# A change to a kernel

A Trainium2 kernel in raw Bass. Each change is traced through the code before it is run; then its result is given, and at the end why.

## The inputs

From the reference program:

~~~python
D_MODEL = 1024
BATCH = 1
SEQ = 256
DEPTH = 1
N_MIXERS = 4
NORM_EPS = 1e-6
GLA_HEADS = 4
GLA_DK = D_MODEL // 2
GLA_DV = D_MODEL
GLA_RANK = 16
GLA_TAU = 16.0
GLA_CHUNK = 64
GLA_IN = 2 * GLA_DK + 2 * GLA_DV + GLA_RANK
RWKV_HEAD = 64
RWKV_HEADS = D_MODEL // RWKV_HEAD
RWKV_DECAY_RANK = 64
RWKV_A_RANK = 64
RWKV_GATE_RANK = 128
RWKV_GN_EPS = 64e-5
RWKV_SHIFT_MIXES = 6
SB_HEADS = 16
SB_HEAD_DIM = D_MODEL // SB_HEADS
SB_BLOCK = 128
ML_HEADS = 4
ML_DK = D_MODEL // 2
ML_DV = D_MODEL
ML_CHUNK = 64
ML_IN = 2 * ML_DK + 2 * ML_DV + 2 * ML_HEADS
FFN_DIM = 2816
CONV_WIDTH = 3
ATT_HEADS = 8
ATT_HEAD_DIM = 128
KV_LATENT = 256
IDX_HEADS = 8
IDX_DIM = 64
TOPK_MAX = 256
Q_BLOCK = 128
ATT_SCALE = ATT_HEAD_DIM ** -0.5
INDEX_SCALE = (IDX_HEADS ** -0.5) * (IDX_DIM ** -0.5)
DN_HEADS = 8
DN_DK = 128
DN_DV = 128
CONV_WIDTH_2 = 4
CHUNK = 64
N_GROUPS = 4
EXPERTS_PER_GROUP = 8
N_EXPERTS = N_GROUPS * EXPERTS_PER_GROUP
EXPERT_TOPK = 2
EXPERT_FF = 512
MOE_BLOCK = 128
def setup_inputs(seed=0):
    out = dict(first_inputs(seed))
    for name, value in second_inputs(seed + 1).items():
        if name != "x":
            out[name + "_2"] = value
    return out
def setup_inputs(seed=0):
    import zlib
    import numpy as np
    out = dict(_drawn_inputs(seed))
    spreads = {}
    factors = {'l0_gla_out_norm': 2.958,
     'l0_norm2': 2.858,
     'l0_ffn_conv_b': 2.822,
     'b_ada_2': 3.515,
     'kv_norm_g_2': 7.494,
     'dn_norm_g_2': 31.643}
    for name, (base, spread) in spreads.items():
        noise = np.random.default_rng([zlib.crc32(name.encode()), seed]).standard_normal(out[name].shape)
        drawn = base * np.exp(spread * noise) if base else spread * noise
        out[name] = jnp.asarray(drawn.astype(out[name].dtype))
    for name, factor in factors.items():
        out[name] = (out[name] * factor).astype(out[name].dtype)
    return out
~~~

## The kernel

This version passes the check below. Parts that the changes do not touch are left out, as marked.

~~~python
from contextlib import ExitStack
import numpy as np
import concourse.bass as bass
from concourse import mybir
F32 = mybir.dt.float32
I32 = mybir.dt.int32
ALU = mybir.AluOpType
ACT = mybir.ActivationFunctionType
AX_X = mybir.AxisListType.X
P = 128
T = 256
NT = T // P
D = 1024
KD = D // P
HALF = 512
# ... lines 16 to 21 left out
FT = FF // P
# ... lines 23 to 30 left out
NH, NDK = 8, 128
# ... lines 32 to 40 left out
def constant_table():
# ... lines 42 to 64 left out
    parts.append(("first", np.broadcast_to(np.arange(8, 0, -1)[None, :], (P, 8))))
    at = 0
    for name, part in parts:
        CONSTS[name] = (at, part.shape[1])
        at += part.shape[1]
    return np.ascontiguousarray(np.concatenate([x[1].astype(np.float32) for x in parts], axis=1))
CONST_TABLE = constant_table()
NCONST = CONST_TABLE.shape[1]
COLS = {}
# ... lines 74 to 78 left out
def build_program(nc, I, out):
    ctx = ExitStack()
    with ctx:
        def sb(name, shape):
            return ctx.enter_context(nc.sbuf_tensor(name, shape, F32))
        S = {}
# ... lines 85 to 88 left out
        main = sb("main", [P, 24 * U])
# ... lines 90 to 92 left out
        ps = ctx.enter_context(nc.psum_tensor("ps", [P, 8, HALF], F32))
        def unit(i, a=0, b=U):
            return main[:, i * U + a:i * U + b]
# ... lines 96 to 107 left out
        def bank(b, n=1):
            return ps[:, b:b + n, :].rearrange("p b c -> p (b c)")
# ... lines 110 to 114 left out
        sem(*[f"ring{i}_loaded" for i in range(RING)], "chunk_done")
        def chunk(n):
            return main[:, (RING0 + 2 * (n % RING)) * U:(RING0 + 2 * (n % RING) + 2) * U]
        def chunk8(n):
            return chunk(n).rearrange("p (k c) -> p k c", k=KD)
        def wide(w, a, n=HALF):
            return w[:, a:a + n].rearrange("(k p) c -> p k c", p=P)
        CHUNKS = []
        def add_chunk(src, k=KD, n=HALF):
            CHUNKS.append((src, k, n))
            return len(CHUNKS) - 1
        w_gla = I["l0_gla_w_in"]
        C_GLA = [add_chunk(wide(w_gla, HALF * i)) for i in range(6)]
        C_GLA_OUT = [add_chunk(wide(I["l0_gla_w_out"], HALF * i)) for i in range(2)]
        N_FIRST = len(CHUNKS)
        w_in = I["w_in_2"].rearrange("b d n -> (b d) n")
        def latent(w):
            return w.rearrange("b h (c p) d -> p (b h c) d", p=P)
        C_CKV = add_chunk(wide(w_in, 1024, LAT), n=LAT)
        C_KW = add_chunk(wide(w_in, 1792, 72), n=72)
        C_QI = add_chunk(wide(w_in, 1280))
        C_QA = [add_chunk(wide(w_in, 0))]
        C_QA.append(add_chunk(wide(w_in, HALF)))
        C_UK = add_chunk(latent(I["w_uk_2"]), k=16, n=P)
# ... lines 139 to 146 stand in the diff
        C_WO = [add_chunk(wide(I["w_out_2"].rearrange("b d n -> (b d) n"), HALF * i)) for i in range(2)]
        N_SECOND = len(CHUNKS)
        def ring_wait(pe, n):
            pe.wait_ge(S[f"ring{n % RING}_loaded"], 16 * (n // RING + 1))
        def load_ring(sp, n):
            if n >= RING:
                sp.wait_ge(S["chunk_done"], n - RING + 1)
            src, k, c = CHUNKS[n]
            dst = chunk(n)[:, 0:k * c].rearrange("p (k c) -> p k c", k=k)
            sp.dma_start(dst, src).then_inc(S[f"ring{n % RING}_loaded"], 16)
# ... lines 157 to 168 left out
        sq = unit(9)
        w_alow = unit(12, 0, KD * GRANK).rearrange("p (k r) -> p k r", k=KD)
        w_aup, b_alpha = main[0:GRANK, 12 * U + 512:12 * U + 1024], main[0:1, 12 * U + 1024:12 * U + 1536]
        alT = main[0:GRANK, 12 * U + 1536:12 * U + 1792]
        ss, rstd = small[:, 0:16], small[:, 16:32]
        up_w = [unit(12 + s).rearrange("p (k g c) -> p k g c", k=KD, g=2) for s in range(2)]
# ... lines 175 to 180 left out
        ada_w = main[:, 10 * U:12 * U].rearrange("p (k c) -> p k c", k=KD)
# ... lines 182 to 184 left out
        h1T = cols8(2)
        qaT, khT, vh, yaT = cols8(3), cols8(4), rows2(5), cols8(6)
# ... lines 187 to 198 left out
        mixed = cols8(1)
# ... lines 200 to 203 left out
        g_in, beta, soft_g = small[:, 160:176], small[:, 176:192], small[:, 192:208]
# ... lines 205 to 207 left out
        rq, rk = cols8(7), cols8(8)
# ... lines 209 to 214 left out
        dstate, vnew = unit(9, 0, 1024).rearrange("p (h c) -> p h c", h=NH), unit(9, 1024).rearrange("p (h c) -> p h c", h=NH)
# ... lines 216 to 221 left out
        eps_col = small[:, 298:299]
        gate_w, up2_w, down2_w = ([unit(12 + 6 * s + 2 * m, 0, 2 * U) for s in range(2)] for m in range(3))
        h2T = cols8(2)
        w_route = unit(3, 0, KD * (NG + NE)).rearrange("p (k c) -> p k c", k=KD)
        xsel = [unit(6, T * i, T * (i + 1)).rearrange("p (k s) -> p k s", k=KD) for i in range(2)]
# ... lines 227 to 238 left out
        gmax, gsum, top1, top2, ratio, gat1, gat2, first = (unit(5, 320 + 2 * i, 322 + 2 * i) for i in range(8))
        spread = unit(5, 384, 448).rearrange("p (j g i) -> p j g i", j=NT, g=NG)
        chosen, gates_e, rank = (unit(5, 448 + 64 * i, 512 + 64 * i) for i in range(3))
        zero_row = main[0:1, 5 * U + 1024:5 * U + 1152]
        ln_g2, ln_b2 = unit(8, 0, 1024), unit(8, 1024)
        gt_row2 = unit(10, 0, 1024)
        STEPS = {}
        for group, steps in (
            ("gate_sums", (("alow_done", 1), ("alpha_done", 1), ("cum_done", 1))),
            ("gla_inputs", (("alow_copied", 1), ("logs_ready", 1), ("end_diff", 1), ("q_ready", 1), ("k_ready", 2))),
# ... lines 249 to 255 stand in the diff
            for step_name, n in steps:
                STEPS[step_name] = (group, before)
                before += n
        def made(step_name):
            return S[STEPS[step_name][0]]
        def after(step_name, n):
            group, before = STEPS[step_name]
            return S[group], before + n
        sem("x_loaded", "consts_loaded", "cols_loaded", "alpha_loaded", "dve_step", "act_step",
            "rows_scaled", "square_summed", "root_taken", "turned", "turned_copied", "norm_var")
# ... lines 266 to 269 left out
        sem("up0_loaded", "up1_loaded", "down0_loaded", "down1_loaded", "up_done", "down_done", "conv_tap",
            "conv_part", "conv_ready", "gate_sig", "hm_ready", "x2_ready", "fnorm_loaded", "x3_ready", "stored")
        sem("ada_loaded", "ada_done", "mod_ready", "cond_ready", "mod_plus", "x_turned", "h1_ready", "ckv_ready", "ckv_turned", "ckvT_ready",
            "kidx_ready", "widx_ready", "qidx_ready", "rel_done", "rel_ready", "rel_used", "qatt_ready", "kh_ready", "vh_ready",
            "conv2_tap", "conv2_ready", "act_silu2", "att_scores", "att_masked", "att_max",
            "att_exp", "att_prob", "att_turned", "att_probT", "att_pv", "ya_ready", "gate_a_ready", "mixed_a_ready")
        sem("rows_small_loaded",
# ... lines 277 to 283 stand in the diff
        block = ctx.enter_context(nc.Block())
        @block.sync
        def _(sp):
            sp.dma_start(x, I["x"].rearrange("b (j p) d -> p (b j) d", p=P)).then_inc(S["x_loaded"], 16)
            sp.dma_start(consts[:], I["consts"]).then_inc(S["consts_loaded"], 16)
            sp.dma_start(cols[:], I["cols"]).then_inc(S["cols_loaded"], 16)
            with nc.allow_non_contiguous_dma(reason="64-byte rows of the low-rank projection"):
# ... lines 291 to 293 left out
            sp.dma_start(dt_row, I["dt_bias_2"].broadcast_to([P, NH])).then_inc(S["rows_small_loaded"], 16)
            sp.dma_start(alog_row, I["a_log_2"].broadcast_to([P, NH])).then_inc(S["rows_small_loaded"], 16)
# ... lines 296 to 329 left out
            sp.wait_ge(S["dn_o"], 4)
            sp.dma_start(ln_g, I["ln_g_2"][:, 0, :].broadcast_to([P, D])).then_inc(S["ln_gb_loaded"], 16)
            sp.dma_start(ln_b, I["ln_b_2"][:, 0, :].broadcast_to([P, D])).then_inc(S["ln_gb_loaded"], 16)
# ... lines 333 to 337 left out
            def load_matrix(e, s, m):
                w, name, k = ((gate_w, "w_gate_2", KD), (up2_w, "w_up_2", KD), (down2_w, "w_down_2", 4))[m]
# ... lines 340 to 343 left out
            sp.wait_ge(S["chunk_done"], N_SECOND - 3)
            load_matrix(1, 1, 1)
            sp.wait_ge(S["chunk_done"], N_SECOND - 2)
            load_matrix(1, 1, 2)
            sp.wait_ge(S["mixed_ready"], 2)
            load_matrix(0, 0, 0)
            sp.wait_ge(S["chunk_done"], N_SECOND - 1)
            load_matrix(0, 0, 2)
            sp.wait_ge(S["chunk_done"], N_SECOND)
            load_matrix(1, 1, 0)
            def load_expert(e, s, done):
                sp.wait_ge(S["expert_done"], done)
# ... lines 356 to 365 left out
        def _(pe):
            def turn_rows(src, banks, done):
                for j in range(NT):
                    for kk in range(2):
                        for q in range(4):
                            m = pe.transpose(ps[:, banks[2 * j + kk], q * P:(q + 1) * P],
                                             src[:, j, (4 * kk + q) * P:(4 * kk + q + 1) * P], ident)
                        m.then_inc(S[done] if done in S else made(done), 1)
            def project_cols(n, banks, lhs=None, first=0, tiles=4, act=None):
                for m4 in range(tiles):
                    for k in range(KD):
                        m = pe.matmul(ps[:, banks[m4 // 2], (m4 % 2) * T:(m4 % 2) * T + T],
                                      chunk8(n)[:, k, m4 * P:(m4 + 1) * P], act[:, k, :], start=(k == 0), stop=(k == KD - 1))
                m.then_inc(S["chunk_done"], 1)
            def project_rows(n, banks, act):
                for j in range(NT):
                    for k in range(KD):
                        m = pe.matmul(ps[:, banks[j], :], act[:, k, j * P:(j + 1) * P], chunk8(n)[:, k, :],
                                      start=(k == 0), stop=(k == KD - 1))
                m.then_inc(S["chunk_done"], 1)
# ... lines 386 to 390 left out
            for k in range(KD):
                m = pe.matmul(ps[0:GRANK, 4, 0:T], w_alow[:, k, :], hT[:, k, :], start=(k == 0), stop=(k == KD - 1))
            m.then_inc(made("alow_done"), 1)
            ring_wait(pe, 0)
            project_cols(0, (0, 1), act=hT)
# ... lines 396 to 400 left out
            ring_wait(pe, 1)
            project_cols(1, (2, 3), act=hT)
# ... lines 403 to 407 left out
            ring_wait(pe, 2)
            project_rows(2, (4, 7), hT)
            ring_wait(pe, 3)
            pe.wait_ge(*after("q_ready", 1))
            project_rows(3, (0, 1), hT)
            ring_wait(pe, 4)
            pe.wait_ge(S["v_copied"], 2)
            project_rows(4, (4, 7), hT)
            ring_wait(pe, 5)
# ... lines 417 to 461 left out
            ring_wait(pe, 6)
            project_rows(6, (2, 4), yT)
            ring_wait(pe, 7)
# ... lines 465 to 471 left out
            def ff_up(i, s, free):
# ... lines 473 to 475 left out
                for g in range(2):
                    for k in range(KD):
                        m = pe.matmul(ps[:, 4 + s, g * T:(g + 1) * T], up_w[s][:, k, g, :], hT[:, k, :],
                                      start=(k == 0), stop=(k == KD - 1))
                m.then_inc(S["up_done"], 1)
            def ff_down(done, loaded, s, last=False):
                pe.wait_ge(S["hm_ready"], done)
# ... lines 483 to 488 left out
            def ada(loaded):
                pe.wait_ge(S["ada_loaded"], loaded)
                for k in range(KD):
                    for q in range(4):
                        m = pe.matmul(ps[q * 32:(q + 1) * 32, 6, 0:P], cond[:, k:k + 1].broadcast_to([P, 32]),
                                      ada_w[:, k, q * P:(q + 1) * P], start=(k == 0), stop=(k == KD - 1))
# ... lines 495 to 516 left out
            def turn_k(src, done):
                for k in range(KD):
                    for j in range(NT):
                        m = pe.transpose(ps[:, 4 + k // 2, (k % 2) * T + j * P:(k % 2) * T + (j + 1) * P], src[:, j, k * P:(k + 1) * P], ident)
                    if k % 2:
                        m.then_inc(S[done] if done in S else made(done), 1)
# ... lines 523 to 527 left out
            ring_wait(pe, C_CKV)
            for j in range(NT):
                for k in range(KD):
                    m = pe.matmul(ps[:, 0, j * LAT:(j + 1) * LAT], h1T[:, k, j * P:(j + 1) * P],
                                  chunk(C_CKV)[:, k * LAT:(k + 1) * LAT], start=(k == 0), stop=(k == KD - 1))
            m.then_inc(S["chunk_done"], 1)
            ring_wait(pe, C_KW)
            kw = chunk(C_KW)[:, 0:KD * 72].rearrange("p (k c) -> p k c", k=KD)
            for k in range(KD):
                pe.matmul(ps[0:IDH, 1, 0:T], kw[:, k, 0:IDH], h1T[:, k, :], start=(k == 0), stop=(k == KD - 1))
            for j in range(NT):
                for k in range(KD):
                    m = pe.matmul(ps[:, 2, j * IH:(j + 1) * IH], h1T[:, k, j * P:(j + 1) * P], kw[:, k, IDH:72],
                                  start=(k == 0), stop=(k == KD - 1))
            m.then_inc(S["chunk_done"], 1)
            ring_wait(pe, C_QI)
            project_cols(C_QI, (4, 5), act=h1T)
# ... lines 545 to 553 left out
            ring_wait(pe, C_QA[0])
            pe.wait_ge(S["widx_ready"], 1)
            project_cols(C_QA[0], (2, 3), act=h1T)
# ... lines 557 to 563 left out
            ring_wait(pe, C_QA[1])
            pe.wait_ge(S["qatt_ready"], 1)
            project_cols(C_QA[1], (2, 3), act=h1T)
            ring_wait(pe, C_UK)
# ... lines 568 to 573 left out
            m.then_inc(S["chunk_done"], 1)
            ring_wait(pe, C_UV)
# ... lines 576 to 579 left out
                    for c in range(2):
                        m = pe.matmul(ps[:, 2 * j + half, :], ckvT[:, c, j * P:(j + 1) * P], uv[:, c, 4 * half:4 * half + 4, :], start=(c == 0), stop=(c == 1))
            m.then_inc(S["chunk_done"], 1)
            pe.wait_ge(S["rel_ready"], 8)
            for i in range(6):
                ring_wait(pe, C_QKVD[i])
                if i >= 2:
# ... lines 587 to 593 stand in the diff
                if n >= 1:
                    pe.wait_ge(S["att_masked"], n)
                for i in range(4):
                    h, w = 4 * g + i, P * (j + 1)
                    m = pe.matmul(ps[:, i // 2, (i % 2) * T:(i % 2) * T + w], qaT[:, h, j * P:(j + 1) * P], khT[:, h, 0:w], start=True, stop=True)
                m.then_inc(S["att_scores"], 1)
            def att_out(n):
                j, g = GROUPS[n]
                pe.wait_ge(S["att_prob"], n + 1)
                if n >= 1:
                    pe.wait_ge(S["att_probT"], n)
                for i in range(4):
                    for s in range(j + 1):
# ... lines 607 to 612 stand in the diff
                    h = 4 * g + i
                    for s in range(j + 1):
                        m = pe.matmul(ps[:, 2 + n % 2, i * P:(i + 1) * P], vh[:, s, h * P:(h + 1) * P], probT[n % 2][:, i, s, :],
# ... lines 616 to 641 stand in the diff
                    pe.wait_ge(*after("ab_y", 1))
# ... lines 643 to 654 stand in the diff
                                  g_in[:, j * 8 + h:j * 8 + h + 1].broadcast_to([P, P]), const("upto"), start=True, stop=True)
            m.then_inc(made("GB_done"), 1)
            pe.wait_ge(*after("gcols_ready", 1))
            for h in range(NH):
                for j in range(NT):
                    m = pe.matmul(ps[:, h // 2, (h % 2) * T + j * P:(h % 2) * T + (j + 1) * P],
                                  beta[:, j * 8 + h:j * 8 + h + 1].broadcast_to([P, P]), ident, start=True, stop=True)
# ... lines 662 to 669 left out
            pe.wait_ge(*after("eGB_ready", 1))
# ... lines 671 to 674 left out
            for j in range(NT):
                for h in range(NH):
# ... lines 677 to 679 left out
            for j in range(NT):
                for h in range(NH):
# ... lines 682 to 684 left out
            for i in range(2):
                ring_wait(pe, C_Z[i])
                project_rows(C_Z[i], (4 + i, 6 + i), h1T)
# ... lines 688 to 711 left out
            def dn_heads(f):
                for h in range(NH):
                    m = f(h)
                return m
            for j in range(NT):
# ... lines 717 to 720 left out
                for half in range(2):
                    c, r = 2 * j + half, half * CH
                    ob = 2 if j == 0 else 6
                    def part(b0, h):
                        return ps[r:r + CH, b0 + h // 4, (h % 4) * P:(h % 4 + 1) * P]
# ... lines 726 to 739 left out
                    dn_heads(lambda h: pe.matmul(part(ob, h), qkT[r:r + CH, 2 * h + j, r:r + CH], vnew[r:r + CH, h, :],
                                                 start=(c == 0 and h % 4 == 0), stop=True, skip_group_check=True)).then_inc(S["dn_o"], 1)
            for i, banks in enumerate(((0, 1), (4, 5))):
                ring_wait(pe, C_GD[i])
                project_cols(C_GD[i], banks, act=h1T)
# ... lines 745 to 748 left out
            for i, banks in enumerate(((2, 3), (6, 7))):
                ring_wait(pe, C_BRD[i])
                project_cols(C_BRD[i], banks, act=ydT)
            pe.wait_ge(S["mixed_ready"], 1)
            for k in range(KD):
                m = pe.matmul(ps[:, 2 + k // 4, (k % 4) * P:(k % 4 + 1) * P], mod[:, 16 + k:17 + k].broadcast_to([P, P]), ident, start=True, stop=True)
            m.then_inc(S["gt_done"], 1)
            pe.wait_ge(S["mixed_ready"], 2)
            for i, banks in enumerate(((0, 4), (1, 5))):
                ring_wait(pe, C_WO[i])
                project_rows(C_WO[i], banks, mixed)
            pe.wait_ge(S["x4_ready"], 2)
# ... lines 761 to 766 left out
            for j in range(NT):
                for k in range(KD):
                    m = pe.matmul(ps[:, 4, j * 36:(j + 1) * 36], h2T[:, k, j * P:(j + 1) * P], w_route[:, k, :], start=(k == 0), stop=(k == KD - 1))
# ... lines 770 to 795 left out
            def turn_selection(src, selected):
                pe.wait_ge(S["selg_ready"], selected)
                for j in range(NT):
                    m = pe.transpose(ps[:, 6, j * P:(j + 1) * P], src[:, j, :], ident)
# ... lines 800 to 810 left out
            def gate_up(s, n):
                pe.wait_ge(S["xs_ready"], n)
                for k in range(KD):
                    for q in range(4):
                        w = (gate_w, up2_w)[q // 2][s].rearrange("p (k c) -> p k c", k=KD)[:, k, (q % 2) * T:(q % 2 + 1) * T]
                        m = pe.matmul(ps[q * SLOTS:(q + 1) * SLOTS, 5, 0:T], xsel[s][:, k, :], w, start=(k == 0), stop=(k == KD - 1))
# ... lines 817 to 871 left out
                pe_expert(NE - 4 + g, g, (NE // 4 - 1) * 96 + (g // 2 + 1) * 48, ahead=(g < 3))
            turn_selection(selg4, pe.snap(blocks) + 2)
            place(y4, pe.snap(blocks))
            pe.drain().then_inc(S["experts_summed"], 1)
            for k in range(KD):
                m = pe.matmul(ps[:, 4 + k // 4, (k % 4) * P:(k % 4 + 1) * P], mod[:, 40 + k:41 + k].broadcast_to([P, P]), ident, start=True, stop=True)
            m.then_inc(S["gt_done"], 1)
        @block.scalar
        def _(act):
            steps = [0]
            def add_squares(srcs, first=0):
                for i, src in enumerate(srcs, first):
                    act.activation(sq[:, i * src.shape[-1]:(i + 1) * src.shape[-1]], src, ACT.Square, accum_out=ss[:, i:i + 1]).then_inc(S["square_summed"], 1)
            def take_root(r, n):
                act.wait_ge(S["norm_var"], r + 1)
                act.activation(rstd[:, 0:n], rstd[:, 0:n], ACT.Sqrt).then_inc(S["root_taken"], 1)
            def norm_root(r, srcs, n):
                add_squares(srcs)
                take_root(r, n)
            def centred_root(n):
                for j in range(NT):
                    act.wait_ge(S["ln_in"], NT * n + j + 1)
                    act.activation(lnt[:, j, :], x[:, j, :], ACT.Copy, accum_out=lsum[:, j:j + 1]).then_inc(S["ln_sum"], 1)
                for j in range(NT):
                    act.wait_ge(S["ln_mean"], NT * n + j + 1)
                    act.activation(lnt[:, j, :], x[:, j, :], ACT.Square, bias=lsum[:, j:j + 1], accum_out=ss[:, j:j + 1]).then_inc(S["square_summed"], 1)
                take_root(6 + n, NT)
# ... lines 899 to 902 left out
            act.activation(soft, z, ACT.Abs).then_inc(S["act_step"], 1)
            act.wait_ge(S["act_step"], 1)
            act.activation(soft, soft, ACT.Exp, scale=-1.0).then_inc(S["act_step"], 1)
            act.wait_ge(S["act_step"], 2)
            act.activation(soft, soft, ACT.Ln, bias=1.0).then_inc(made("alpha_soft"), 1)
# ... lines 908 to 915 left out
            for half, banks in ((0, (4, 7)), (1, (0, 1))):
                act.wait_ge(S["chunk_done"], 3 + half)
                for j in range(NT):
                    act.activation(v_rows[:, j, half * HALF:(half + 1) * HALF], bank(banks[j]), ACT.Copy).then_inc(S["v_copied"], 1)
            for half, banks in ((0, (4, 7)), (1, (2, 3))):
                act.wait_ge(S["chunk_done"], 5 + half)
# ... lines 922 to 933 left out
            def ff_taps(done, s, i):
                act.wait_ge(S["up_done"], done + 1)
                for g in range(2):
                    act.activation(conv[s][:, g, :], ps[:, 4 + s, g * T:(g + 1) * T], ACT.Identity,
                                   scale=cols[:, bass.ds(COLS["conv_w"][0] + 2 * 2 * FT + g * FT + i, 1)],
                                   bias=cols[:, bass.ds(COLS["conv_b"][0] + g * FT + i, 1)]).then_inc(S["conv_tap"], 1)
                act.wait_ge(S["conv_ready"], done + 1)
# ... lines 941 to 950 left out
            for k in range(4):
                act.wait_ge(S["x_turned"], k // 2 + 1)
                act.activation(h1T[:, k, :], ps[:, 4 + k // 2, (k % 2) * T:(k % 2 + 1) * T], ACT.Identity, scale=mod[:, 8 + k:9 + k], bias=mod[:, k:k + 1]).then_inc(S["h1_ready"], 1)
            act.wait_ge(S["chunk_done"], C_CKV + 1)
            norm_root(4, [ps[:, 0, j * LAT:(j + 1) * LAT] for j in range(NT)], NT)
            act.wait_ge(S["chunk_done"], C_KW + 1)
            act.activation(kiT[IDH:P, :], ps[0:IDH, 1, 0:T], ACT.Copy).then_inc(S["kidx_ready"], 1)
            act.wait_ge(S["chunk_done"], C_QI + 1)
            act.activation(qiT.rearrange("p k t -> p (k t)"), bank(4, 2), ACT.Copy).then_inc(S["qidx_ready"], 1)
            for j in range(NT):
# ... lines 961 to 967 left out
                act.wait_ge(S["chunk_done"], C_QA[j] + 1)
                act.activation(qaT[:, 4 * j:4 * j + 4, :].rearrange("p k t -> p (k t)"), bank(2, 2), ACT.Copy).then_inc(S["qatt_ready"], 1)
            act.wait_ge(S["chunk_done"], C_UK + 1)
            for i in range(2):
                act.activation(khT[:, 4 * i:4 * i + 4, :].rearrange("p k t -> p (k t)"), bank(2 * i, 2), ACT.Copy).then_inc(S["kh_ready"], 1)
            act.wait_ge(S["chunk_done"], C_UV + 1)
            for j in range(NT):
                act.activation(vh[:, j, :], bank(2 * j, 2), ACT.Copy).then_inc(S["vh_ready"], 2)
            for n in range(24):
                act.wait_ge(S["chunk_done"], C_QKVD[n // 4] + 1)
                b = 4 + (n // 4) % 2 * 2 + (n % 4) // 2
                act.activation(dnT[:, n, :], ps[:, b, (n % 2) * T:(n % 2 + 1) * T], ACT.Copy,
                               scale=col("dn_conv")[:, 3 * 24 + n:3 * 24 + n + 1]).then_inc(S["conv2_tap"], 1)
# ... lines 981 to 986 stand in the diff
                for i in range(4):
# ... lines 988 to 1001 stand in the diff
            act.activation(rk, kT, ACT.Square).then_inc(made("l2_sq"), 1)
            act.wait_ge(S["chunk_done"], C_AB + 1)
            ab = ps[:, 0, 0:32].rearrange("p (j c) -> p j c", j=NT)
            act.activation(beta.rearrange("p (j c) -> p j c", j=NT), ab[:, :, 8:16], ACT.Sigmoid).then_inc(made("beta_ready"), 1)
            act.wait_ge(*after("ab_y", 1))
            act.activation(soft_g, g_in, ACT.Abs).then_inc(made("ab_abs"), 1)
# ... lines 1008 to 1020 stand in the diff
            act.wait_ge(*after("tail_diff", 1))
            act.activation(tail, tail, ACT.Exp).then_inc(made("G_exp"), 1)
            act.wait_ge(*after("dec_ready", 1))
            act.activation(decay, decay, ACT.Exp).then_inc(made("dec_exp"), 1)
            act.activation(eGB.rearrange("p n c -> p (n c)"), bank(4, 4), ACT.Exp).then_inc(made("eGB_ready"), 1)
            for i in range(2):
                act.wait_ge(S["chunk_done"], C_Z[i] + 1)
                act.wait_ge(*after("qkT_ready", 1))
                for j in range(NT):
                    act.activation(z_rows[:, j, i * HALF:(i + 1) * HALF], bank(4 + i + 2 * j), ACT.Silu).then_inc(S["z_ready"], 1)
            act.wait_ge(*after("X_turned", 1))
            for g in range(4):
                act.activation(X[:, 4 * g:4 * g + 4, :].rearrange("p n c -> p (n c)"), bank(4 + g), ACT.Copy).then_inc(S["X_ready"], 1)
            for n in range(16):
                act.wait_ge(S["X_done"], n + 1)
                g = n % 4
# ... lines 1037 to 1049 stand in the diff
            act.wait_ge(S["x4_ready"], 2)
            for k in range(4):
                act.wait_ge(S["h2_turned"], k // 2 + 1)
                act.activation(h2T[:, k, :], ps[:, 4 + k // 2, (k % 2) * T:(k % 2 + 1) * T], ACT.Identity, scale=mod[:, 32 + k:33 + k],
                               bias=mod[:, 24 + k:25 + k]).then_inc(S["h2_ready"], 1)
            act.wait_ge(S["logits_ready"], 1)
            act.activation(grp[:, :, 4:8], grp[:, :, 0:4], ACT.Exp).then_inc(S["group_exp"], 1)
# ... lines 1057 to 1105 left out
            act.wait_ge(S["gt_done"], 2)
            act.activation(gt_row2, bank(4, 2), ACT.Copy).then_inc(S["gt_ready"], 1)
            centred_root(1)
        @block.vector
        def _(dve):
# ... lines 1111 to 1116 left out
            def norm_scale(r, sums, n, width, eps=RMS_EPS):
                dve.wait_ge(S["square_summed"], sums)
                dve.tensor_scalar(rstd[:, 0:n], ss[:, 0:n], 1.0 / width, eps, ALU.mult, ALU.add).then_inc(S["norm_var"], 1)
# ... lines 1120 to 1124 left out
            def copy_turned(dst, banks, gain, turned, first, done):
                for j in range(NT):
                    for kk in range(2):
                        dve.wait_ge(S[turned], first + 2 * j + kk + 1)
                        dve.tensor_tensor(dst[:, 4 * kk:4 * kk + 4, j * P:(j + 1) * P],
                                          bank(banks[2 * j + kk]).rearrange("p (k t) -> p k t", k=4),
                                          gain[:, 4 * kk:4 * kk + 4].unsqueeze(2).broadcast_to([P, 4, P]), ALU.mult).then_inc(S[done] if done in S else made(done), 1)
# ... lines 1132 to 1174 left out
            for half, banks in ((0, (2, 4)), (1, (3, 7))):
                dve.wait_ge(S["chunk_done"], 7 + half)
# ... lines 1177 to 1183 left out
            def ff_conv(done, s, i, taps):
# ... lines 1185 to 1195 left out
            def ff_mul(done, s, free):
                dve.wait_ge(S["gate_sig"], done + 1)
# ... lines 1198 to 1200 left out
            def take_ada(done):
                dve.wait_ge(S["ada_done"], done)
                dve.tensor_copy(ada_rows, ps[:, 6, 0:P]).then_inc(S["ada_rows_ready"], 1)
            def modulation(i, done):
                dve.wait_ge(S["ada_turned"], done)
# ... lines 1206 to 1232 left out
            for k in range(4, KD):
                dve.wait_ge(S["x_turned"], k // 2 + 1)
                dve.tensor_scalar(h1T[:, k, :], ps[:, 4 + k // 2, (k % 2) * T:(k % 2 + 1) * T], mod[:, 8 + k:9 + k], mod[:, k:k + 1], ALU.mult, ALU.add).then_inc(S["h1_ready"], 1)
# ... lines 1236 to 1240 left out
            dve.wait_ge(S["chunk_done"], C_KW + 1)
# ... lines 1242 to 1271 left out
            for n in range(24):
# ... lines 1273 to 1280 left out
                m.then_inc(S["conv2_ready"], 1)
            for n in range(4):
# ... lines 1283 to 1286 left out
                dve.tensor_tensor(prob[n % 2][:, :, 0:w], bank(0, 2).rearrange("p (h s) -> p h s", h=4)[:, :, 0:w],
                                  keep[:, j, 0:w].unsqueeze(1).broadcast_to([P, 4, w]), ALU.add).then_inc(S["att_masked"], 1)
                dve.wait_ge(S["att_masked"], n + 1)
                step(dve.reduce_max(amax[:, 4 * n:4 * n + 4], prob[n % 2][:, :, 0:w], AX_X))
                dve.tensor_scalar(amax[:, 4 * n:4 * n + 4], amax[:, 4 * n:4 * n + 4], -ATT_SCALE, None, ALU.mult).then_inc(S["att_max"], 1)
                dve.wait_ge(S["att_exp"], 4 * n + 4)
                step(dve.reciprocal(asum[:, 4 * n:4 * n + 4], asum[:, 4 * n:4 * n + 4]))
# ... lines 1294 to 1306 stand in the diff
            per_head = lambda row: row.unsqueeze(1).broadcast_to([P, NT, NH])
            gj = g_in.rearrange("p (j c) -> p j c", j=NT)
            dve.tensor_tensor(gj, ab[:, :, 0:8], per_head(dt_row), ALU.add).then_inc(made("ab_y"), 1)
            dve.wait_ge(*after("ab_y", 1))
            dve.wait_ge(*after("ab_soft", 1))
            dve.wait_ge(*after("ea_ready", 1))
            step(dve.scalar_tensor_tensor(out=g_in, in0=g_in, scalar=0.0, in1=soft_g, op0=ALU.max, op1=ALU.add))
            dve.scalar_tensor_tensor(out=gj, in0=gj, scalar=-1.0, in1=per_head(ea_row), op0=ALU.mult, op1=ALU.mult).then_inc(made("g_ready"), 1)
# ... lines 1315 to 1320 stand in the diff
            dve.tensor_tensor(tail, G_end, G_col, ALU.subtract).then_inc(made("tail_diff"), 1)
            dve.wait_ge(*after("GB_done", 1))
            for n in range(16):
                h, j = n // 2, n % 2
                m = dve.tensor_scalar(decay[:, n, :], ps[:, 4 + n // 4, (n % 4) * P:(n % 4 + 1) * P], G_col[:, j * 8 + h:j * 8 + h + 1], 0.0,
                                      ALU.subtract, ALU.min)
            m.then_inc(made("dec_ready"), 1)
            dve.wait_ge(*after("G_exp", 2))
            step(dve.tensor_tensor(beG, beta, eG, ALU.mult))
            dve.wait_ge(*after("dec_exp", 1))
# ... lines 1331 to 1340 left out
            def rows_times(dst, b0, scal, done):
                for j in range(NT):
                    m = dve.tensor_tensor(dst[:, j, :].rearrange("p (h c) -> p h c", h=NH), bank(b0 + 2 * j, 2).rearrange("p (h c) -> p h c", h=NH),
                                          scal[:, j * 8:(j + 1) * 8].unsqueeze(2).broadcast_to([P, NH, P]), ALU.mult)
                m.then_inc(S[done] if done in S else made(done), 1)
# ... lines 1346 to 1362 left out
            for j in range(NT):
                for half in range(2):
# ... lines 1365 to 1374 left out
                        dve.tensor_copy(dstate.rearrange("p h c -> p (h c)"), bank(4, 2)).then_inc(S["dstate_ready"], 1)
                    else:
                        dve.wait_ge(S["dn_inter"], c)
                        dve.wait_ge(S["dstate_ready"], c)
                        for h in range(NH):
# ... lines 1380 to 1383 left out
            norm_scale(5, 4 * NT + NT * GH + NT * NH, NT * NH, P)
            for j in range(NT):
                for h in range(NH):
# ... lines 1387 to 1391 left out
            for i, b0 in enumerate((2, 6)):
                dve.wait_ge(S["chunk_done"], C_BRD[i] + 1)
# ... lines 1394 to 1396 left out
                step(dve.tensor_tensor(gate_d[:, part, :].rearrange(flat), bank(b0, 2), gate_d[:, part, :].rearrange(flat), ALU.mult))
                dve.tensor_tensor(mixed[:, part, :].rearrange(flat), mixed[:, part, :].rearrange(flat), gate_d[:, part, :].rearrange(flat),
                                  ALU.add).then_inc(S["mixed_ready"], 1)
            def layer_norm(n, banks, waits, gate, sums, params, gain, shift, done):
                for j in range(NT):
# ... lines 1402 to 1405 left out
                    dve.scalar_tensor_tensor(out=x[:, j, :], in0=x[:, j, :], scalar=ALPHA, in1=lnt[:, j, :], op0=ALU.mult, op1=ALU.add).then_inc(S["ln_in"], 1)
                for j in range(NT):
                    dve.wait_ge(S["ln_sum"], NT * n + j + 1)
                    dve.tensor_scalar(lsum[:, j:j + 1], lsum[:, j:j + 1], -1.0 / D, None, ALU.mult).then_inc(S["ln_mean"], 1)
                dve.wait_ge(S["ln_mean"], NT * n + NT)
# ... lines 1411 to 1414 left out
                for j in range(NT):
                    dve.scalar_tensor_tensor(out=x[:, j, :], in0=centred[:, j, :], scalar=rstd[:, j:j + 1], in1=shift, op0=ALU.mult, op1=ALU.add).then_inc(S[done], 1)
            dve.wait_ge(S["gt_ready"], 1)
            SUMS5 = 4 * NT + NT * GH + NT * NH
            layer_norm(0, {(0, 0): 0, (1, 0): 4, (0, 1): 1, (1, 1): 5},
                       [(S["chunk_done"], C_WO[0] + 1), (S["chunk_done"], C_WO[1] + 1)], gt_row, SUMS5 + NT,
                       (S["ln_gb_loaded"], 32), ln_g, ln_b, "x4_ready")
            for k in range(4, KD):
# ... lines 1423 to 1432 left out
            def earliest_max(values, n, top, onehot):
                step(dve.reduce_max(top, values, AX_X))
                step(dve.tensor_tensor(cand[:, :, 0:n], values, wide8(top, n), ALU.is_equal))
                step(dve.tensor_tensor(cand[:, :, 0:n], cand[:, :, 0:n], const("first")[:, 0:n].unsqueeze(1).broadcast_to([P, NT, n]), ALU.mult))
                step(dve.reduce_max(first, cand[:, :, 0:n], AX_X))
                step(dve.tensor_tensor(onehot, cand[:, :, 0:n], wide8(first, n), ALU.is_equal))
# ... lines 1439 to 1460 left out
            for src, dst in ((both8, chosen), (gate8, gates_e)):
                for j in range(NT):
                    m = dve.tensor_tensor(dst[:, j * NE:(j + 1) * NE].rearrange("p (g i) -> p g i", g=NG), src[:, j].unsqueeze(1).broadcast_to([P, NG, EPG]),
# ... lines 1464 to 1540 left out
            dve.wait_ge(S["gt_ready"], 2)
            dve.wait_ge(S["experts_summed"], 1)
            layer_norm(1, {(0, 0): 0, (0, 1): 1, (1, 0): 2, (1, 1): 3}, [(S["gt_ready"], 2), (S["gt_ready"], 2)], gt_row2, SUMS5 + 2 * NT,
                       (S["ln_gb2_loaded"], 32), ln_g2, ln_b2, "x5_ready")
        @block.gpsimd
        def _(pool):
            pool.memset(eps_col, 1e-6).then_inc(S["eps_ready"], 1)
# ... lines 1548 to 1559 left out
            pool.wait_ge(*after("eGB_ready", 1))
# ... lines 1561 to 1579 left out
def kernel(**inputs):
# ... lines 1581 to 1584 left out
    I = {n: nc.dram_tensor(f"in_{n}", a.shape, F32, kind="ExternalInput").ap() for n, a in arrays.items()}
# ... lines 1586 to 1589 left out
~~~

## The check

Each version is built for the chip and then run in the instruction-level simulator with its race detector on. The run must end, and the outputs must be finite and agree with the reference within bounds. A version can fail by a data race, a semaphore race, a deadlock, NaN or inf, wrong values, a read of memory that it has not written, or a refusal by the build. The simulator fills memory that was never written with NaN and refuses most reads of bytes that still belong to an earlier tile.

## Change 1, to the kernel above

~~~diff
--- before.py
+++ after.py
@@ -139,8 +139,8 @@
         C_UV = add_chunk(latent(I["w_uv_2"]), k=16, n=P)
         C_QKVD = [add_chunk(wide(w_in, 1864 + HALF * i)) for i in range(6)]
         C_GA = [add_chunk(wide(w_in, 5976 + HALF * i)) for i in range(2)]
+        C_AB = add_chunk(wide(w_in, 4936, 16), n=16)
         C_BRA = [add_chunk(wide(I["w_br_att_2"].rearrange("b d n -> (b d) n"), HALF * i)) for i in range(2)]
-        C_AB = add_chunk(wide(w_in, 4936, 16), n=16)
         C_Z = [add_chunk(wide(w_in, 4952 + HALF * i)) for i in range(2)]
         C_GD = [add_chunk(wide(w_in, 7000 + HALF * i)) for i in range(2)]
         C_BRD = [add_chunk(wide(I["w_br_dn_2"].rearrange("b d n -> (b d) n"), HALF * i)) for i in range(2)]
@@ -249,7 +249,7 @@
             ("gla_decays", (("alpha_soft", 1), ("cum_ready", 1), ("decays_ready", 2), ("end_decay", 1))),
             ("delta_sums", (("l2_sum", 2), ("gcols_done", 1), ("GB_done", 1), ("bB_done", 1), ("kk_done", 1), ("kq_done", 1), ("k_turned", 1), ("v_turned", 1), ("X_turned", 1), ("w_done", 1))),
             ("delta_ready", (("ab_y", 1), ("g_ready", 1), ("qk_norm", 2), ("gcols_ready", 1), ("tail_diff", 1), ("dec_ready", 1), ("dbeta_ready", 1), ("AT_ready", 1), ("qkT_ready", 1), ("k_rows_ready", 2), ("v_rows_ready", 1))),
-            ("delta_decays", (("l2_sq", 2), ("beta_ready", 1), ("ab_abs", 2), ("ab_soft", 1), ("ea_ready", 1), ("l2_root", 2), ("G_exp", 2), ("dec_exp", 1), ("eGB_ready", 1))),
+            ("delta_decays", (("l2_sq", 2), ("beta_ready", 1), ("ab_abs", 2), ("ea_ready", 1), ("ab_soft", 1), ("l2_root", 2), ("G_exp", 2), ("dec_exp", 1), ("eGB_ready", 1))),
         ):
             sem(group)
             before = 0
@@ -277,7 +277,7 @@
             "qd2_ready", "z_ready",
             "level_masked", "XT_ready", "X_ready", "T1_done", "N1_ready", "X_done", "XT_done", "nw_ready", "u_done",
             "ws_done", "vnew_ready", "dn_inter", "dn_upd", "dstate_ready", "dn_o", "gate_d_ready", "yd_ready", "yd_turned", "ydT_ready",
-            "mixed_ready", "gt_done", "gt_ready", "ln_in", "ln_sum", "ln_mean", "ln_gb_loaded", "x4_ready", "eps_ready")
+            "mixed_ready", "gt_done", "gt_ready", "ln_in", "ln_sum", "ln_mean", "ln_gb_loaded", "x4_ready", "eps_ready", "l2_log")
         sem("route_loaded", "h2_turned", "h2_ready", "logits_done", "logits_ready", "group_exp", "ratio_exp", "ratio_in", "chosen_ready", "ranks_done",
             "tables_ready", "zero_ready", "experts_a_loaded", "experts_b_loaded", "expert_done", "sel_ready", "xs_done", "xs_ready",
             "gate_up_done", "gate_act", "h_ready", "h_turned", "hT_ready", "down2_done", "yexp_ready", "placed", "selg_turned", "selgT_ready", "xs_scaled", "experts_summed", "x5_ready", "ln_gb2_loaded", "xrows_ready", "xs_turned", "selg_ready", "ada_rows_ready", "ada_turned")
@@ -587,7 +587,6 @@
                     pe.wait_ge(S["conv2_ready"], 4 * (i - 1))
                 project_cols(C_QKVD[i], (4, 5) if i % 2 == 0 else (6, 7), act=h1T)
             pe.wait_ge(S["vh_ready"], 4)
-            pe.wait_ge(S["conv2_ready"], 24)
             GROUPS = [(j, g) for j in range(NT) for g in range(2)]
             def att_scores(n):
                 j, g = GROUPS[n]
@@ -607,6 +606,8 @@
                         m = pe.transpose(ps[:, 4 + i // 2, ((i % 2) * 2 + s) * P:((i % 2) * 2 + s + 1) * P], prob[n % 2][:, i, s * P:(s + 1) * P], ident)
                 m.then_inc(S["att_turned"], 1)
                 pe.wait_ge(S["att_probT"], n + 1)
+                if n == 0:
+                    pe.wait_ge(S["gate_a_ready"], 1)
                 if n >= 2:
                     pe.wait_ge(S["ya_ready"], n - 1)
                 for i in range(4):
@@ -616,26 +617,28 @@
                                       start=(s == 0), stop=(s == j))
                 m.then_inc(S["att_pv"], 1)
             att_scores(0)
+            ring_wait(pe, C_GA[0])
+            project_cols(C_GA[0], (2, 3), act=h1T)
+            pe.wait_ge(S["conv2_ready"], 24)
+            ring_wait(pe, C_GA[1])
             for n in range(4):
                 if n + 1 < 4:
                     att_scores(n + 1)
+                for k in range(KD):
+                    m = pe.matmul(ps[:, 6 + n // 2, (n % 2) * T:(n % 2 + 1) * T], chunk8(C_GA[1])[:, k, n * P:(n + 1) * P], h1T[:, k, :],
+                                  start=(k == 0), stop=(k == KD - 1))
+                if n == 3:
+                    m.then_inc(S["chunk_done"], 1)
                 att_out(n)
-            pe.wait_ge(S["att_masked"], 4)
-            pe.wait_ge(S["ya_ready"], 4)
-            for i in range(2):
-                ring_wait(pe, C_GA[i])
-                project_cols(C_GA[i], (2 * i, 2 * i + 1), act=h1T)
-            for i in range(2):
-                ring_wait(pe, C_BRA[i])
-                project_cols(C_BRA[i], (4 + 2 * i, 5 + 2 * i), act=yaT)
             ring_wait(pe, C_AB)
             ab = chunk(C_AB)[:, 0:KD * 16].rearrange("p (k c) -> p k c", k=KD)
-            pe.wait_ge(S["gate_a_ready"], 2)
+            pe.wait_ge(S["att_masked"], 4)
             for j in range(NT):
                 for k in range(KD):
                     m = pe.matmul(ps[:, 0, j * 16:(j + 1) * 16], h1T[:, k, j * P:(j + 1) * P], ab[:, k, :], start=(k == 0), stop=(k == KD - 1))
             m.then_inc(S["chunk_done"], 1)
-            pe.wait_ge(S["mixed_a_ready"], 2)
+            pe.wait_ge(S["gate_a_ready"], 2)
+            pe.wait_ge(S["ya_ready"], 4)
             for i, (r, b0) in enumerate(((rq, 4), (rk, 0))):
                 pe.wait_ge(*after("l2_sq", i + 1))
                 if i == 1:
@@ -643,12 +646,17 @@
                 for b in range(4):
                     m = pe.matmul(bank(b0 + b), const("ones"), r[:, 2 * b:2 * b + 2, :], start=True, stop=True)
                 m.then_inc(made("l2_sum"), 1)
+            pe.wait_ge(S["l2_log"], 1)
+            for i in range(2):
+                ring_wait(pe, C_BRA[i])
+                project_cols(C_BRA[i], (4 + 2 * i, 5 + 2 * i), act=yaT)
             pe.wait_ge(*after("g_ready", 1))
-            pe.wait_ge(*after("l2_root", 2))
+            pe.wait_ge(S["l2_log"], 2)
             for j in range(NT):
                 pe.matmul(ps[:, 0, j * 8:(j + 1) * 8], const("upto"), g_in[:, j * 8:(j + 1) * 8], start=True, stop=True)
                 m = pe.matmul(ps[:, 0, 16 + j * 8:24 + j * 8], const("chunk"), g_in[:, j * 8:(j + 1) * 8], start=True, stop=True)
             m.then_inc(made("gcols_done"), 1)
+            pe.wait_ge(S["mixed_a_ready"], 2)
             for h in range(NH):
                 for j in range(NT):
                     m = pe.matmul(ps[:, 4 + h // 2, (h % 2) * T + j * P:(h % 2) * T + (j + 1) * P],
@@ -981,6 +989,9 @@
             for i in range(3):
                 act.wait_ge(S["conv2_ready"], 8 * (i + 1))
                 act.activation(dnT[:, 8 * i:8 * i + 8, :], dnT[:, 8 * i:8 * i + 8, :], ACT.Silu).then_inc(S["act_silu2"], 1)
+            def gate_a(i, b0):
+                act.wait_ge(S["chunk_done"], C_GA[i] + 1)
+                act.activation(mixed[:, 4 * i:4 * i + 4, :].rearrange("p k t -> p (k t)"), bank(b0, 2), ACT.Sigmoid).then_inc(S["gate_a_ready"], 1)
             for n in range(4):
                 j = n // 2
                 act.wait_ge(S["att_max"], n + 1)
@@ -988,14 +999,14 @@
                     w = P * (j + 1)
                     act.activation(prob[n % 2][:, i, 0:w], prob[n % 2][:, i, 0:w], ACT.Exp, scale=ATT_SCALE, bias=amax[:, 4 * n + i:4 * n + i + 1],
                                    accum_out=asum[:, 4 * n + i:4 * n + i + 1]).then_inc(S["att_exp"], 1)
+                if n == 0:
+                    gate_a(0, 2)
                 act.wait_ge(S["att_turned"], n + 1)
                 if n >= 2:
                     act.wait_ge(S["att_pv"], n - 1)
                 act.activation(probT[n % 2][:, :, 0:j + 1, :].rearrange("p h s q -> p h (s q)"),
                                bank(4, 2).rearrange("p (h c) -> p h c", h=4)[:, :, 0:P * (j + 1)], ACT.Copy).then_inc(S["att_probT"], 1)
-            for i in range(2):
-                act.wait_ge(S["chunk_done"], C_GA[i] + 1)
-                act.activation(mixed[:, 4 * i:4 * i + 4, :].rearrange("p k t -> p (k t)"), bank(2 * i, 2), ACT.Sigmoid).then_inc(S["gate_a_ready"], 1)
+            gate_a(1, 6)
             act.wait_ge(S["att_pv"], 4)
             act.wait_ge(S["eps_ready"], 1)
             act.activation(rq, qT, ACT.Square).then_inc(made("l2_sq"), 1)
@@ -1008,13 +1019,14 @@
             act.wait_ge(*after("ab_abs", 1))
             act.activation(soft_g, soft_g, ACT.Exp, scale=-1.0).then_inc(made("ab_abs"), 1)
             act.wait_ge(*after("ab_abs", 2))
-            act.activation(soft_g, soft_g, ACT.Ln, bias=1.0).then_inc(made("ab_soft"), 1)
             act.wait_ge(S["rows_small_loaded"], 32)
             act.activation(ea_row, alog_row, ACT.Exp).then_inc(made("ea_ready"), 1)
+            act.activation(soft_g, soft_g, ACT.Ln, bias=1.0).then_inc(made("ab_soft"), 1)
             for i, (r, b0) in enumerate(((rq, 4), (rk, 0))):
                 act.wait_ge(*after("l2_sum", i + 1))
-                act.activation(r.rearrange("p k t -> p (k t)"), bank(b0, 4), ACT.Ln, bias=eps_col).then_inc(S["act_step"], 1)
-                act.wait_ge(S["act_step"], 3 + i)
+                act.activation(r.rearrange("p k t -> p (k t)"), bank(b0, 4), ACT.Ln, bias=eps_col).then_inc(S["l2_log"], 1)
+            for i, r in enumerate((rq, rk)):
+                act.wait_ge(S["l2_log"], i + 1)
                 act.activation(r, r, ACT.Exp, scale=-0.5).then_inc(made("l2_root"), 1)
             act.wait_ge(*after("gcols_ready", 1))
             act.activation(eG, G_col, ACT.Exp).then_inc(made("G_exp"), 1)
@@ -1037,13 +1049,13 @@
                 act.activation(X[:, 4 * g:4 * g + 4, :].rearrange("p n c -> p (n c)"), bank(4 + g), ACT.Copy).then_inc(S["X_ready"], 1)
             act.wait_ge(*after("w_done", 1))
             act.activation(nwT.rearrange("p n c -> p (n c)"), bank(4, 4), ACT.Copy, scale=-1.0).then_inc(S["nw_ready"], 1)
+            for j in range(NT):
+                act.wait_ge(S["dn_o"], 2 * j + 2)
+                add_squares([ps[:, (2 if j == 0 else 6) + h // 4, (h % 4) * P:(h % 4 + 1) * P] for h in range(NH)], j * NH)
+            take_root(5, NT * NH)
             for i, b0 in enumerate((0, 4)):
                 act.wait_ge(S["chunk_done"], C_GD[i] + 1)
                 act.activation(gate_d[:, 4 * i:4 * i + 4, :].rearrange("p k t -> p (k t)"), bank(b0, 2), ACT.Sigmoid).then_inc(S["gate_d_ready"], 1)
-            for j in range(NT):
-                act.wait_ge(S["dn_o"], 2 * j + 2)
-                add_squares([ps[:, (2 if j == 0 else 6) + h // 4, (h % 4) * P:(h % 4 + 1) * P] for h in range(NH)], j * NH)
-            take_root(5, NT * NH)
             act.wait_ge(S["gt_done"], 1)
             act.activation(gt_row, bank(2, 2), ACT.Copy).then_inc(S["gt_ready"], 1)
             centred_root(0)
@@ -1294,13 +1306,11 @@
                 for i in range(4):
                     m = dve.tensor_scalar(prob[n % 2][:, i, 0:w], prob[n % 2][:, i, 0:w], asum[:, 4 * n + i:4 * n + i + 1], None, ALU.mult)
                 m.then_inc(S["att_prob"], 1)
-                dve.wait_ge(S["att_pv"], n + 1)
-                dve.tensor_copy(yaT[:, 4 * (n % 2):4 * (n % 2) + 4, j * P:(j + 1) * P], bank(2 + n % 2).rearrange("p (h q) -> p h q", h=4)).then_inc(S["ya_ready"], 1)
-            for i in range(2):
-                dve.wait_ge(S["chunk_done"], C_BRA[i] + 1)
-                dve.wait_ge(S["gate_a_ready"], i + 1)
-                m4 = mixed[:, 4 * i:4 * i + 4, :].rearrange("p k t -> p (k t)")
-                dve.tensor_tensor(m4, m4, bank(4 + 2 * i, 2), ALU.mult).then_inc(S["mixed_a_ready"], 1)
+                for done in ((n - 1,) if n < 3 else (2, 3)):
+                    if done >= 0:
+                        dve.wait_ge(S["att_pv"], done + 1)
+                        dve.tensor_copy(yaT[:, 4 * (done % 2):4 * (done % 2) + 4, done // 2 * P:(done // 2 + 1) * P],
+                                        bank(2 + done % 2).rearrange("p (h q) -> p h q", h=4)).then_inc(S["ya_ready"], 1)
             dve.wait_ge(*after("beta_ready", 1))
             dve.wait_ge(S["rows_small_loaded"], 32)
             ab = ps[:, 0, 0:32].rearrange("p (j c) -> p j c", j=NT)
@@ -1315,6 +1325,11 @@
             for i, (r, t, s) in enumerate(((rq, qT, NDK ** -0.5), (rk, kT, 1.0))):
                 dve.wait_ge(*after("l2_root", i + 1))
                 dve.scalar_tensor_tensor(out=t, in0=t, scalar=s, in1=r, op0=ALU.mult, op1=ALU.mult).then_inc(made("qk_norm"), 1)
+            for i in range(2):
+                dve.wait_ge(S["chunk_done"], C_BRA[i] + 1)
+                dve.wait_ge(S["gate_a_ready"], i + 1)
+                m4 = mixed[:, 4 * i:4 * i + 4, :].rearrange("p k t -> p (k t)")
+                dve.tensor_tensor(m4, m4, bank(4 + 2 * i, 2), ALU.mult).then_inc(S["mixed_a_ready"], 1)
             dve.wait_ge(*after("gcols_done", 1))
             dve.tensor_copy(small[:, 208:240], ps[:, 0, 0:32]).then_inc(made("gcols_ready"), 1)
             dve.wait_ge(*after("gcols_ready", 1))
~~~

### Trace

1. Hunks in order.
 - CHUNKS: `C_AB` moves ahead of `C_BRA`. The indices become GA 21 and 22, AB 23, BRA 24 and 25.
 - STEPS: `ea_ready` moves before `ab_soft` in `delta_decays`.
 - New semaphore `l2_log`.
 - PE attention: the `conv2_ready` 24 wait moves later. GA0 goes to banks 2,3 after `att_scores(0)`, and GA1 is spread over the group loop in banks 6,7. `att_out(0)` gains a `gate_a_ready` 1 wait.
 - PE after attention: the order becomes AB (bank 0), l2 sums, BRA (banks 4-7), gcols, then a `mixed_a_ready` wait.
 - ScalarE: `gate_a(0, 2)` runs inside group 0 and `gate_a(1, 6)` after the loop. ea precedes the soft Ln. Two Ln steps count `l2_log`, followed by two Exp steps.
 - ScalarE tail: the output-norm squares and `take_root(5, ...)` move ahead of the `gate_d` sigmoids.
 - VectorE: the ya copies are delayed by one group, and the mixed products move behind `qk_norm`.

2. Chunk order. PE consumes GA0, GA1, AB, BRA0, BRA1, which is the list order 21 to 25. `chunk_done` is 22 after GA0, 23 after the n = 3 part of GA1, and 24 after AB. The waits `C_GA[i] + 1` and `C_AB + 1` therefore name the right counts. The SP lines between ring loads are left out.

3. Do the early scores and GA0 hit live banks without `conv2_ready` 24? `att_scores(0)` writes banks 0,1 and GA0 writes banks 2,3. Their last readers are the `vh` copies, `bank(2 * j, 2)`, each adding 2, and PE waits for `vh_ready` 4. Banks 4-7 belong to QKVD and are touched only after `pe.wait_ge(S["conv2_ready"], 24)`. That line closes it.

4. Group loop by hand.
 - n = 0: scores(1) waits for `att_masked` 1, then GA1 part 0 fills bank 6 columns 0-255. `att_out(0)` transposes into banks 4,5 and waits for `att_probT` 1 and `gate_a_ready` 1, then PV goes to bank 2. ScalarE reaches `gate_a(0, 2)` after the four exps. It needs `chunk_done` 22, already issued before the loop, so there is no cycle.
 - n = 2: PV returns to bank 2 and waits for `ya_ready` 1. VectorE gives that at its n = 1, after `att_pv` 1.
 - n = 3: PV in bank 3 waits for `ya_ready` 2, given at VectorE's n = 2. VectorE's n = 3 runs copies 2 and 3, reaching `ya_ready` 4.
 - GA1's two groups per bank are closed one after the other. The Trainium skill's PSUM page says `first_mm` clears bits and not data, so the finished half stays.

5. Does the delayed ya copy free `prob` too early? At n = 2 VectorE rewrites `prob[0]`, having waited for `att_pv` 1 at n = 1. PE issued the transposes of group 0 before that PV, and matmuls complete in program order. At n = 3 the earlier wait is `att_pv` 2. Both are covered.

6. `mixed` is unit 1 and its first half is now written during group 0. The homes of `keep`, `qiT` and neighbours are left out, so this place stays undecided.

7. AB and sums. AB in bank 0 follows `att_masked` 4, the last read of scores. The rq sums in banks 4-7 follow `gate_a_ready` 2 (banks 6,7) and `att_probT` 4 (banks 4,5). The rk sums in banks 0-3 follow `ya_ready` 4 and `ab_y`, which itself follows `beta_ready`. BRA in banks 4-7 follows `l2_log` 1, and gcols in bank 0 follows `l2_log` 2. GB in banks 4-7 follows `mixed_a_ready` 2. VectorE reaches mixed after `l2_root` 2 and `g_ready`, none of which needs GB, so no cycle appears.

8. `delta_decays`: ScalarE's increments run l2_sq 1-2, beta 3, abs 4-5, ea 6, soft 7, roots 8-9. The new tuple gives the same numbers. `act_step` loses two increments; no printed later wait uses it.

9. The moved squares. The removed order was: ScalarE first passed `act.wait_ge(S["chunk_done"], C_GD[i] + 1)`, and PE issues GD after the whole j/half loop of the delta rule. Now the first wait is `act.wait_ge(S["dn_o"], 2 * j + 2)` with j = 0, meaning `dn_o` 2. PE raises `dn_o` once per c, so 2 is reached after c = 1, with c = 2 and c = 3 still to run.

10. Which bytes does the square write? `act.activation(sq[:, i * src.shape[-1]:...], src, ACT.Square, accum_out=...)` has a full output as well as its sum. With `src` 128 wide and `first` = 0, the eight calls write `sq` columns 0 to 1023. `sq = unit(9)`.

11. Who else owns them? `dstate, vnew = unit(9, 0, 1024)..., unit(9, 1024)...`. Columns 0-1023 of unit 9 are exactly `dstate`. VectorE makes it by `dve.tensor_copy(dstate..., bank(4, 2))` and, on later chunks, under `dve.wait_ge(S["dstate_ready"], c)` inside the head loop. It carries the state across all four chunks, so it is live for c = 2 and c = 3.

12. Can another line order these? VectorE's waits in the loop are `dn_inter`, `dstate_ready` and others partly left out; ScalarE's next signals are `square_summed` and `root_taken`. `norm_scale(5, ...)`, the consumer of those sums, stands after the loop. On the ScalarE side only `dn_o` 2 stands before the write. It orders neither the state update of c = 1 nor any use at c = 2 and 3. Could `sq` be rebound in a left-out line? No printed line does so; unit 9 is the printed binding.

13. The j = 1 squares write columns 1024-2047, which is `vnew`, after `dn_o` 4. The last printed `vnew` reader is the `dn_o` matmul itself, so that half looks ordered. `gate_d` coming later has no printed reader ahead of `take_root(5, ...)`, so it makes no cycle.

14. Weighing. The attention reshuffle, bank reuse and counts hold on the printed lines. The moved squares scribble over the live recurrent state `dstate` from ScalarE while VectorE and PE still use it, with no semaphore between. Wrong values would follow, but the unordered accesses are met first by the race detector. The forecast is a data race on unit 9, during the second half of the delta-rule loop.

Verdict before the run: it fails with a data race (chance of passing: 6 in 100).

### Result

The version failed with a data race.

~~~text
RaceCondition: Single-core race (core 0)
WRITE(main) without proper synchronization with prior op WRITE(main) which is DVE instruction #451, but this WRITE is only synchronized with DVE instructions through #450.
Prior Instruction I-6959 : DVE TensorScalarPtr wait:S[dstate_ready]>=1 out=[dt.float32@main_set+18432:[[49152, 128], [1, 128]]] in=[dt.float32@main_set+18432:[[49152, 128], [1, 128]], dt.float32@main_set+6271:[[49152, 128], [1, 1]], dt.float32@ps_set+2048:[[4096, 128], [1, 128]]] op0=AluOpType.mult reverse0=False op1=AluOpType.add reverse1=False apply_transpose=False is_tensor_scalar_addr=False is_scalar_tensor_tensor=True is_tensor_tensor_scan=False negate_second_output=False 
Current Instruction I-5301 : ACT Activation wait:S[dn_o]>=2 out=[dt.float32@main_set+18432:[[49152, 128], [1, 128]], dt.float32@small_set:[[384, 128], [1, 1]]] in=[dt.float32@ps_set+1024:[[4096, 128], [1, 128]], 0, 1, 0] func=ActivationFunctionType.Square  update:S[square_summed]++1
Prior Instruction Traceback:
  File
~~~

## Trying a fix

Steps 10 to 12 found this: the message's Square, released by `S[dn_o]>=2`, overwrites `main` column 18432, `dstate`, against DVE #451. The repair is to hold both square groups until `dn_o` 4. A PE wait also replaces the moved `gate_d` sigmoids' lost precedence over `take_root(5, ...)`.

~~~diff
--- before.py
+++ after.py
@@ -751,4 +751,5 @@
                 ring_wait(pe, C_GD[i])
                 project_cols(C_GD[i], banks, act=h1T)
+            pe.wait_ge(S["gate_d_ready"], 2)
             pe.wait_ge(S["yd_ready"], 2)
             pe.wait_ge(S["gate_d_ready"], 2)
@@ -1051,5 +1052,5 @@
             act.activation(nwT.rearrange("p n c -> p (n c)"), bank(4, 4), ACT.Copy, scale=-1.0).then_inc(S["nw_ready"], 1)
             for j in range(NT):
-                act.wait_ge(S["dn_o"], 2 * j + 2)
+                act.wait_ge(S["dn_o"], 4)
                 add_squares([ps[:, (2 if j == 0 else 6) + h // 4, (h % 4) * P:(h % 4 + 1) * P] for h in range(NH)], j * NH)
             take_root(5, NT * NH)
~~~

`dn_o` 4 ends the last printed `vnew` read and likely follows every `dstate` update, as the old `C_GD` wait did. The squares still precede the sigmoids. The PE wait keeps later writes off banks 0, 1, 4 and 5 until both sigmoids have read them; ScalarE needs nothing later from PE to reach them, so no cycle appears. A left-out reliance on the old order remains the risk, and it looks small. Chance of passing: 88 in 100.

The patched version passed the check.

The run confirms that the order on `dn_o` 4 removes the race; the patched version was not run on a chip. This cures the fault, giving up the j = 0 squares' overlap with c = 2 and 3. "Hold both square groups" changes one: `2 * j + 2` is already 4 for j = 1. Putting the squares back behind the sigmoids would also serve. The added PE wait does nothing: the context of the diff already has `pe.wait_ge(S["gate_d_ready"], 2)` two lines below it, with only the wait for `yd_ready` between. The precedence that the try wanted to replace was therefore still kept by that line, and the changed `dn_o` count alone is the repair. The message shows that `dn_o` 2 does not cover the `dstate` update of c = 1, so `dn_o` 4 would not by itself cover an update at c = 3. Whether there is one stands in left-out lines; the run reports no race there.

## Why change 1 failed

Two engines may write the same bytes only if a semaphore orders them, as the code and the message show. Before the change, PE issued GD after the whole delta loop, so its `chunk_done` waits held the squares back; the full chain is likely, since waits are left out. The Trainium skill's architecture page says engines run in parallel and synchronize only through semaphores, so a chip run would be exposed too.

The trace in hindsight. Steps 9 to 12 decided it, and step 12 already names "the state update of c = 1", the update in the message. Step 14 puts the race "during the second half of the delta-rule loop", but the prior write named is that of c = 1, in the first half (j = 0). Recounted and right: chunks 21 to 25, `delta_decays` 6 and 7, columns 0 to 1023. Step 6 left `mixed` open because of left-out lines, and step 13 rests on the printed `vnew` readers only. The patched version keeps the attention reshuffle and still writes the j = 1 squares over `vnew` after `dn_o` 4. It passes, so both places hold in the simulator.

To carry over. When an activation with `accum_out` is moved earlier, trace its full-width output as well as its sum: find every other name for that scratch unit, check that each write and read under those names is ordered either before or after the moved instruction, and check that no value still needed is overwritten.
